# A change to a kernel

A Trainium2 kernel in Tile for eight cores. Each change is traced through the code before it is run; then its result is given, and at the end why.

## The inputs

From the reference program:

~~~python
D_MODEL = 2048
BATCH = 1
SEQ = 256
DEPTH = 2
SSD_HEADS = 32
SSD_HEAD_DIM = 64
SSD_WIDTH = SSD_HEADS * SSD_HEAD_DIM
SSD_STATE = 128
SSD_GROUPS = 4
SSD_CONV = 4
SSD_CHUNK = 128
SSD_CONV_DIM = SSD_WIDTH + 2 * SSD_GROUPS * SSD_STATE
DT_MIN = 0.001
DT_MAX = 0.1
SB_HEADS = 16
SB_HEAD_DIM = 128
SB_WIDTH = SB_HEADS * SB_HEAD_DIM
SB_BLOCK = 128
IN_DIM = SSD_WIDTH + SSD_CONV_DIM + SSD_HEADS + 3 * SB_WIDTH
MIX_WIDTH = SSD_WIDTH + SB_WIDTH
POOL_WINDOWS = (2, 4, 8, 16)
POOL_GROUP = D_MODEL // len(POOL_WINDOWS)
D_FF = 4 * D_MODEL
EPS = 1e-6
kernel_name = 'hybrid_ssd_stickbreak_pool_trunk'
_drawn_inputs = setup_float32
def setup_float32(seed: int = 0) -> dict:
    key = jax.random.key(0)
    ks = jax.random.split(key, 20)
    ne = (DEPTH + 1) // 2
    no = DEPTH // 2
    f32 = jnp.float32
    def normal(k, shape, s):
        return jax.random.normal(k, shape, f32) * s
    def gain(k, shape):
        return 1.0 + 0.02 * jax.random.normal(k, shape, f32)
    dt0 = jnp.exp(jax.random.uniform(ks[5], (ne, SSD_HEADS), f32, math.log(DT_MIN), math.log(DT_MAX)))
    return {
        'x': normal(ks[0], (BATCH, SEQ, D_MODEL), 1.0),
        'hyb_norm': gain(ks[1], (ne, D_MODEL)),
        'hyb_w_in': normal(ks[2], (ne, D_MODEL, IN_DIM), D_MODEL ** -0.5),
        'ssd_conv_w': normal(ks[3], (ne, SSD_CONV, SSD_CONV_DIM), SSD_CONV ** -0.5),
        'ssd_conv_b': normal(ks[4], (ne, SSD_CONV_DIM), 0.02),
        'ssd_dt_bias': dt0 + jnp.log(-jnp.expm1(-dt0)),
        'ssd_a_log': jnp.log(jax.random.uniform(ks[6], (ne, SSD_HEADS), f32, 1.0, 16.0)),
        'ssd_d': 1.0 + 0.1 * jax.random.normal(ks[7], (ne, SSD_HEADS), f32),
        'ssd_out_norm': gain(ks[8], (ne, SSD_WIDTH)),
        'sb_q_norm': gain(ks[9], (ne, SB_HEAD_DIM)),
        'sb_k_norm': gain(ks[10], (ne, SB_HEAD_DIM)),
        'hyb_w_out': normal(ks[11], (ne, MIX_WIDTH, D_MODEL), MIX_WIDTH ** -0.5),
        'pool_norm': gain(ks[12], (no, D_MODEL)),
        'pool_w': normal(ks[13], (no, len(POOL_WINDOWS), POOL_GROUP, POOL_GROUP), POOL_GROUP ** -0.5),
        'pool_b': normal(ks[14], (no, D_MODEL), 0.02),
        'pool_scale': gain(ks[15], (no, D_MODEL)),
        'mlp_norm': gain(ks[16], (DEPTH, D_MODEL)),
        'mlp_w_up': normal(ks[17], (DEPTH, D_MODEL, D_FF), D_MODEL ** -0.5),
        'mlp_w_down': normal(ks[18], (DEPTH, D_FF, D_MODEL), D_FF ** -0.5),
    }
def setup_float32(seed=0):
    import zlib
    import numpy as np
    out = dict(_drawn_inputs(seed))
    spreads = {}
    factors = {'ssd_conv_b': 3.349,
     'ssd_out_norm': 4.717,
     'sb_q_norm': 8.0,
     'sb_k_norm': 21.883,
     'pool_norm': 19.87,
     'pool_b': 15.188,
     'pool_scale': 17.9,
     'mlp_norm': 2.772}
    for name, (base, spread) in spreads.items():
        noise = np.random.default_rng([zlib.crc32(name.encode()), seed]).standard_normal(out[name].shape)
        drawn = base * np.exp(spread * noise) if base else spread * noise
        out[name] = __import__('jax').numpy.asarray(drawn.astype(out[name].dtype))
    for name, factor in factors.items():
        out[name] = (out[name] * factor).astype(out[name].dtype)
    return out
def setup_inputs():
    return {k: jnp.asarray(v).astype(jnp.bfloat16) for k, v in setup_float32(0).items()}
~~~

## The kernel

This version passes the check below.

~~~python
import ml_dtypes
import numpy as np
from concourse import bass, mybir
from concourse.replica_groups import get_hbm_peer
ALL = ("core_a", "core_b", "hbm")
GR = [list(range(8))]
BF = mybir.dt.bfloat16
F32 = mybir.dt.float32
ACT = mybir.ActivationFunctionType
OP = mybir.AluOpType
EPS = 1e-6
SYNC = mybir.DependencyInfo(mybir.DependencyClass.Sync, mybir.DependencyReason.DATA)
D = 2048
def input_shard_spec():
    return {
        "mlp_norm": (None, ALL),
        "pool_norm": (None, ALL),
        "pool_b": (None, ALL),
        "pool_scale": (None, ALL),
        "ssd_out_norm": (None, ALL),
        "ssd_dt_bias": (None, ALL),
        "ssd_a_log": (None, ALL),
        "ssd_d": (None, ALL),
        "pool_w": (None, ("core_a", "core_b"), None, "hbm"),
        "mlp_w_up": (None, None, ALL),
    }
def const_tables():
    i = np.arange(128)
    ident = np.eye(128)
    uinc = (i[:, None] <= i[None, :]) * 1.0
    ustr = (i[:, None] < i[None, :]) * 1.0
    lstr = (i[:, None] > i[None, :]) * 1.0
    ones = np.ones((128, 128))
    neg = -1e30 * (i[:, None] >= i[None, :])
    c = np.concatenate([ident, uinc, ones, uinc, neg, lstr], axis=1)
    pool = np.zeros((4, 128, 3, 128))
    for g, win in enumerate((2, 4, 8, 16)):
        t, tp = i[:, None], i[None, :]
        band = (t <= tp) & (t > tp - win)
        pool[g, :, 0, :] = band / np.minimum(tp + 1, win) - ident
        pool[g, :, 1, :] = band / win - ident
        pool[g, :, 2, :] = ((t - 128) > tp - win) / win
    b = ml_dtypes.bfloat16
    return c.astype(b), pool.reshape(4, 128, 384).astype(b)
def kernel(tc, ins, outs):
    nc = tc.nc
    V, S, G, T = nc.vector, nc.scalar, nc.gpsimd, nc.tensor
    cst_np, pool_np = const_tables()
    cst_d = nc.inline_tensor(cst_np, name="cst_tab")
    pool_d = nc.inline_tensor(pool_np, name="pool_tab")
    import contextlib
    with contextlib.ExitStack() as es:
        wp = es.enter_context(tc.tile_pool(name="wp", bufs=1))
        cp = es.enter_context(tc.tile_pool(name="cp", bufs=1))
        tp = es.enter_context(tc.tile_pool(name="tp", bufs=2))
        mx_es = contextlib.ExitStack()
        mp = mx_es.enter_context(tc.tile_pool(name="mp", bufs=1))
        mt = mx_es.enter_context(tc.tile_pool(name="mt", bufs=2))
        ps_dn = es.enter_context(tc.psum_pool(name="ps_dn", bufs=4))
        ps_up = es.enter_context(tc.psum_pool(name="ps_up", bufs=2))
        ps_ms = es.enter_context(tc.psum_pool(name="ps_ms", bufs=2))
        S.preload_act_table_set("natural_log_exp_and_others")
        def mc(name, shape, dt):
            return mp.tile(shape, dt, name=name)
        def ct(name, shape, dt):
            return cp.tile(shape, dt, name=name)
        es.enter_context(tc.manual_schedule())
        x = ins["x"]
        w_in = ins["hyb_w_in"]
        cst = ct("cst", [128, 768], BF)
        rows_h = mc("rows_h", [16, 128], BF)
        rows_c = mc("rows_c", [15, 128], BF)
        rows_s = mc("rows_s", [10, 128], BF)
        sml = mc("sml", [128, 12], BF)
        xt = [tp.tile([128, D], BF, name="allx_m") for h in range(2)]
        for q in range(2):
            for h in range(2):
                nc.sync.dma_start(
                    out=xt[h][:, q * 1024 : q * 1024 + 1024], in_=x[0, h * 128 : (h + 1) * 128, q * 1024 : q * 1024 + 1024]
                )
        nc.scalar.dma_start(out=cst[:, 0:128], in_=cst_d[:, 0:128])
        nc.scalar.dma_start(out=rows_h[:], in_=ins["hyb_norm"][0, :].rearrange("(a b) -> a b", b=128))
        ident, uinc, ones = cst[:, 0:128], cst[:, 128:256], cst[:, 256:384]
        mask3 = cst[:, 128:512]
        neg, lstr = cst[:, 512:640], cst[:, 640:768]
        sp = nc.sync.partition_id()
        ap_ = nc.scalar.partition_id()
        gp = nc.gpsimd.partition_id()
        vp = V.partition_id()
        par = V.snap(vp % 2)
        hist = []
        def wload(out, in_, flight=4, after=None):
            d = nc.sync.dma_start(out=out, in_=in_)
            if after is not None:
                tc.add_manual_dep(d.ins, after.ins.name, SYNC, reason="exchange first")
            if len(hist) >= flight:
                tc.add_manual_dep(d.ins, hist[-flight].ins.name, SYNC, reason="few in flight")
            hist.append(d)
        def wcols(start, n):
            return w_in[0, :, bass.ds(start, n)].rearrange("(k p) c -> p k c", p=128)
        w_xbc = wp.tile([128, 16, 512], BF, name="w_xbc")
        w_vz = wp.tile([128, 16, 512], BF, name="w_vz")
        w_v, w_z = w_vz[:, :, 0:256], w_vz[:, :, 256:512]
        w_bc, w_dt = w_xbc[:, :, 256:384], w_xbc[:, :, 384:388]
        w_qk = wp.tile([128, 16, 512], BF, name="w_qk")
        def load_in(dst, start, n):
            src = wcols(start, n)
            for k in range(0, 16, 4):
                wload(dst[:, k : k + 4, :], src[:, k : k + 4, :], 4)
        def load_bc(dst, start, n):
            src = wcols(start, n)
            for k in range(0, 16, 8):
                wload(dst[:, k : k + 8, :], src[:, k : k + 8, :], 4)
        load_in(w_xbc[:, :, 0:256], sp * 256 + 2048, 256)
        load_bc(w_bc, (sp // 2) * 128 + (sp % 2) * 512 + 4096, 128)
        wload(w_dt, wcols(sp * 4 + 5120, 4), 4)
        load_in(w_qk[:, :, 0:256], sp * 256 + 5152, 256)
        load_in(w_z, sp * 256, 256)
        load_in(w_qk[:, :, 256:512], sp * 256 + 7200, 256)
        load_in(w_v, sp * 256 + 9248, 256)
        cw, cb = ins["ssd_conv_w"], ins["ssd_conv_b"]
        rows2 = lambda ap: ap.rearrange("(a b) -> a b", b=128)
        abc = (ap_ // 2) * 128 + (ap_ % 2) * 512 + 2048
        gbc = (gp // 2) * 128 + (gp % 2) * 512 + 2048
        nc.scalar.dma_start(out=rows_c[0:4, :], in_=cw[0, :, bass.ds(ap_ * 256, 128)])
        nc.scalar.dma_start(out=rows_c[4:8, :], in_=cw[0, :, bass.ds(ap_ * 256 + 128, 128)])
        nc.scalar.dma_start(out=rows_c[8:12, :], in_=cw[0, :, bass.ds(abc, 128)])
        nc.gpsimd.dma_start(out=rows_c[12:14, :], in_=rows2(cb[0, bass.ds(gp * 256, 256)]))
        nc.gpsimd.dma_start(out=rows_c[14:15, :], in_=rows2(cb[0, bass.ds(gbc, 128)]))
        nc.scalar.dma_start(out=cst[:, 128:768], in_=cst_d[:, 128:768])
        nc.gpsimd.dma_start(out=sml[:, 0:4], in_=ins["ssd_dt_bias"][0, :].partition_broadcast(128))
        nc.gpsimd.dma_start(out=sml[:, 4:8], in_=ins["ssd_a_log"][0, :].partition_broadcast(128))
        nc.gpsimd.dma_start(out=sml[:, 8:12], in_=ins["ssd_d"][0, :].partition_broadcast(128))
        for r, n, ap in (
            (0, 2, ins["ssd_out_norm"][0, :]), (2, 1, ins["sb_q_norm"][0, :]), (3, 1, ins["sb_k_norm"][0, :]),
            (4, 2, ins["mlp_norm"][0, :]), (6, 2, ins["mlp_norm"][1, :]), (8, 2, ins["pool_norm"][0, :]),
        ):
            nc.gpsimd.dma_start(out=rows_s[r : r + n, :], in_=rows2(ap))
        ones_f = mc("ones_f", [128, 128], F32)
        V.memset(ones_f[:], 1.0)
        w_up, w_dn = [[None] * 2, [None] * 2], [None] * 2
        pending = []
        def load_up(layer, q, pool, name):
            src = ins["mlp_w_up"][layer].rearrange("(k p) c -> p k c", p=128)
            def piece(k, **kw):
                if k == 0:
                    w_up[layer][q] = pool.tile([128, 16, 512], BF, name=name)
                wload(w_up[layer][q][:, k : k + 2, :], src[:, k : k + 2, q * 512 : q * 512 + 512], **kw)
            pending.extend((piece, k) for k in range(0, 16, 2))
        def load_dn0(q, pool, name):
            src = ins["mlp_w_down"][0, bass.ds(sp * 1024 + q * 512, 512), :].rearrange("(k p) c -> p k c", p=128)
            def piece(kn, **kw):
                n, k = kn // 4, kn % 4
                if kn == 0:
                    w_dn[q] = pool.tile([128, 4, D], BF, name=name)
                wload(w_dn[q][:, k, n * 1024 : n * 1024 + 1024], src[:, k, n * 1024 : n * 1024 + 1024], **kw)
            pending.extend((piece, k) for k in range(8))
        def release(n, after=None, flight=3):
            for _ in range(min(n, len(pending))):
                fn, k = pending.pop(0)
                fn(k, after=after, flight=flight)
        w_out = wp.tile([128, 32, 256], BF, name="w_out")
        wo = ins["hyb_w_out"][0, :, bass.ds(sp * 256, 256)].rearrange("(k p) c -> p k c", p=128)
        for k in range(0, 32, 4):
            wload(w_out[:, k : k + 4, :], wo[:, k : k + 4, :])
        xo = ct("xo", [128, 2, 256], BF)
        wload(xo[:], x[0, :, bass.ds(sp * 256, 256)].rearrange("(h p) c -> p h c", p=128))
        load_up(0, 0, wp, "w_up0a")
        load_up(0, 1, wp, "w_up0b")
        release(6, flight=4)
        def inv_sqrt(out, in_):
            S.activation(out=out, in_=in_, func=ACT.Ln)
            S.activation(out=out, in_=out, func=ACT.Exp, scale=-0.5)
        def gather(dst, src, pat="R p f -> S p R f"):
            with tc.collective(replica_groups=GR, shared_outs=[dst], sems=1) as cc:
                (r,) = cc.sems
                inc = cc.remote_dma_broadcast_einops(dst, src, remote_sem=r, repeat=pat)
                cc.wait_inc(r, inc, acquire=[dst])
        def gathers(pairs):
            with tc.collective(replica_groups=GR, shared_outs=[d for d, _ in pairs], sems=len(pairs)) as cc:
                incs = [
                    cc.remote_dma_broadcast_einops(d, s_, remote_sem=r, repeat="R p f -> S p R f")
                    for (d, s_), r in zip(pairs, cc.sems)
                ]
                for (d, _), r, inc in zip(pairs, cc.sems, incs):
                    cc.wait_inc(r, inc, acquire=[d])
        class Block:
            def __init__(self, pairs, extra=0):
                self.pairs = [list(p) for p in pairs]
                self.es = contextlib.ExitStack()
                self.cc = self.es.enter_context(
                    tc.collective(replica_groups=GR, shared_outs=[p[0] for p in pairs], sems=len(pairs) + extra)
                )
                self.sems = list(self.cc.sems)
                self.incs = [None] * len(pairs)
            def send_free(self, i, j, src):
                self.incs[i] = self.cc.remote_dma_broadcast_einops(
                    self.pairs[i][0], src, remote_sem=self.sems[i], repeat="R p f -> S p R f", local_sem=self.sems[j]
                )
            def settle(self, j, src):
                self.cc.wait_inc(
                    self.sems[j], nc.gpsimd.remote_dma_broadcast_local_sem_inc, acquire_for_writing=[src],
                    block_collective=True,
                )
            def send(self, i, src=None, **pattern):
                dst, s0 = self.pairs[i]
                pattern = pattern or {"repeat": "R p f -> S p R f"}
                self.incs[i] = self.cc.remote_dma_broadcast_einops(
                    dst, s0 if src is None else src, remote_sem=self.sems[i], **pattern
                )
            def sibling(self, i, src, j=None):
                own = {} if j is None else {"local_sem": self.sems[j]}
                for arm in tc.SwitchCoreId([mybir.EngineType.Pool], n=128):
                    peer = get_hbm_peer(arm.pa)
                    self.cc.remote_dma(
                        self.pairs[i][0], src, remote_sem=self.sems[i], pid=peer.peer_pid,
                        routing_id=peer.peer_routing_id, dma_engine_mask=peer.peer_dma_mask, **own,
                    )
                    if own:
                        self.cc.wait_inc(
                            self.sems[j], peer.peer_dma_mask.bit_count(), acquire_for_writing=[src], block_collective=True
                        )
                    self.incs[i] = peer.peer_dma_mask.bit_count()
            def exchange(self, i, src):
                self.send(i, src, rearrange="R p S f -> S p R f")
            def wait(self, i):
                self.cc.wait_inc(self.sems[i], self.incs[i], acquire=[self.pairs[i][0]])
            def close(self):
                self.es.close()
        junk = ct("junk", [128, 256], BF)
        junk2 = tp.tile([128, 8, 256], BF, name="po")
        ss4 = mc("ss4", [128, 2, 2], F32)
        g_ps = ps_ms.tile([128, 16], BF, name="ms")
        T.transpose(g_ps[:], rows_h[:], ident[0:16, 0:16])
        g_h = mc("g_h", [128, 16], F32)
        V.tensor_copy(g_h[:], g_ps[:])
        hT = mc("hT", [128, 16, 256], BF)
        eps_c = mc("eps_c", [128, 1], F32)
        V.memset(eps_c[:], EPS)
        xp = mc("xp", [128, 3, 260], BF)
        V.memset(xp[:, :, 0:4], 0.0)
        def xpose(q, h, n_dve):
            tr = ps_dn.tile([128, 8, 128], BF, name="dn")
            for j in range(8):
                k = q * 8 + j
                T.transpose(tr[:, j, :], xt[h][:, k * 128 : (k + 1) * 128], ident)
            V.tensor_tensor(
                out=hT[:, q * 8 : q * 8 + n_dve, h * 128 : (h + 1) * 128], in0=tr[:, 0:n_dve, :],
                in1=g_h[:, q * 8 : q * 8 + n_dve].unsqueeze(2).to_broadcast([128, n_dve, 128]), op=OP.mult,
            )
            for j in range(n_dve, 8):
                S.activation(
                    out=hT[:, q * 8 + j, h * 128 : (h + 1) * 128], in_=tr[:, j, :], func=ACT.Copy,
                    scale=g_h[:, q * 8 + j : q * 8 + j + 1],
                )
        for q in range(2):
            for h in range(2):
                S.activation(
                    out=junk2[:, 0:4, :].rearrange("p a b -> p (a b)"), in_=xt[h][:, q * 1024 : q * 1024 + 1024],
                    func=ACT.Square, accum_out=ss4[:, q, h : h + 1],
                )
        xpose(0, 0, 8)
        xpose(0, 1, 8)
        xpose(1, 0, 8)
        xpose(1, 1, 5)
        def proj_t(ps, w, ks=range(16)):
            for k in ks:
                T.matmul(ps, lhsT=w[:, k, :], rhs=hT[:, k, :], start=(k == 0), stop=(k == 15))
        def proj(ps, w, h, ks=range(16)):
            for k in ks:
                T.matmul(ps, lhsT=hT[:, k, h * 128 : h * 128 + 128], rhs=w[:, k, :], start=(k == 0), stop=(k == 15))
        px = [ps_up.tile([128, 256], F32, name="up") for _ in range(2)]
        w_x = [w_xbc[:, :, 0:128], w_xbc[:, :, 128:256]]
        proj_t(px[0][:], w_x[0], range(8))
        proj_t(px[1][:], w_x[1], range(8))
        rx = mc("rx", [128, 2], F32)
        V.tensor_tensor(out=rx[:], in0=ss4[:, 0, :], in1=ss4[:, 1, :], op=OP.add)
        V.tensor_scalar(out=rx[:], in0=rx[:], scalar1=1.0 / D, scalar2=EPS, op0=OP.mult, op1=OP.add)
        inv_sqrt(rx[:], rx[:])
        def row_bcast(dst_ps, col):
            for h in range(2):
                df = mt.tile([128, 128], F32, name="dg_f")
                V.tensor_scalar(out=df[:], in0=ident, scalar1=col[:, h : h + 1], scalar2=None, op0=OP.mult)
                T.matmul(dst_ps[:, h * 128 : (h + 1) * 128], lhsT=ones_f[:], rhs=df[:], start=True, stop=True)
        vr_ps = ps_ms.tile([128, 15], BF, name="ms")
        T.transpose(vr_ps[:], rows_c[:], ident[0:15, 0:15])
        vcc = mc("vcc", [128, 15], F32)
        V.tensor_copy(vcc[:], vr_ps[:])
        dgc = tp.tile([128, 12, 128], BF, name="rv")
        def conv_diag(b):
            for j in range(4 * b, 4 * b + 4):
                V.tensor_scalar(out=dgc[:, j, :], in0=ident, scalar1=vcc[:, j : j + 1], scalar2=None, op0=OP.mult)
        conv_diag(0)
        for b in range(2):
            proj_t(px[b][:], w_x[b], range(8, 16))
        rxb_ps = ps_ms.tile([128, 256], F32, name="ms")
        row_bcast(rxb_ps, rx)
        rxb = mc("rxb", [128, 256], F32)
        S.copy(rxb[:], rxb_ps[:])
        conv_diag(1)
        V.tensor_tensor(out=xp[:, 0, 4:260], in0=px[0][:], in1=rxb[:], op=OP.mult)
        V.tensor_tensor(out=xp[:, 1, 4:260], in0=px[1][:], in1=rxb[:], op=OP.mult)
        conv_diag(2)
        def conv(ps, b):
            for tap in range(4):
                T.matmul(
                    ps, lhsT=dgc[:, 4 * b + tap, :], rhs=xp[:, b, 1 + tap : 257 + tap], start=(tap == 0), stop=(tap == 3)
                )
        def sig_act(out, in_):
            S.activation(out=out, in_=in_, func=ACT.Exp, scale=-1.0)
            S.activation(out=out, in_=out, func=ACT.Ln, bias=1.0)
            S.activation(out=out, in_=out, func=ACT.Exp, scale=-1.0)
        pbc = ps_ms.tile([128, 256], F32, name="ms")
        proj_t(pbc[:], w_bc)
        xh = mc("xh", [128, 2, 256], F32)
        pxc = []
        for b in range(2):
            pxc.append(ps_dn.tile([128, 256], F32, name="dn"))
            conv(pxc[b][:], b)
        V.tensor_tensor(out=xp[:, 2, 4:260], in0=pbc[:], in1=rxb[:], op=OP.mult)
        for b in range(2):
            V.tensor_scalar(
                out=xh[:, b, :], in0=pxc[b][:], scalar1=vcc[:, 12 + b : 13 + b], scalar2=-80.0, op0=OP.add, op1=OP.max
            )
        xe = mc("xe", [128, 2, 256], F32)
        sig_act(xe[:], xh[:])
        dps = ps_ms.tile([128, 2, 4], F32, name="ms")
        for h in range(2):
            proj(dps[:, h, :], w_dt, h)
        pbc_c = ps_dn.tile([128, 256], F32, name="dn")
        conv(pbc_c[:], 2)
        smf = mc("smf", [128, 12], F32)
        V.tensor_copy(smf[:], sml[:])
        nega = mc("nega", [128, 4], F32)
        S.activation(out=nega[:], in_=smf[:, 4:8], func=ACT.Exp)
        dtr = mc("dtr", [128, 2, 4], F32)
        for h in range(2):
            V.scalar_tensor_tensor(
                out=dtr[:, h, :], in0=dps[:, h, :], scalar=rx[:, h : h + 1], in1=smf[:, 0:4], op0=OP.mult, op1=OP.add
            )
        dta = mc("dta", [128, 2, 4], F32)
        dt = mc("dt", [128, 2, 4], F32)
        da = mc("da", [128, 2, 4], F32)
        S.activation(out=dta[:], in_=dtr[:], func=ACT.Abs)
        S.activation(out=dta[:], in_=dta[:], func=ACT.Exp, scale=-1.0)
        S.activation(out=dta[:], in_=dta[:], func=ACT.Ln, bias=1.0)
        bh = mc("bh", [128, 256], F32)
        V.tensor_scalar(out=bh[:], in0=pbc_c[:], scalar1=vcc[:, 14:15], scalar2=-80.0, op0=OP.add, op1=OP.max)
        be = mc("be", [128, 256], F32)
        sig_act(be[:], bh[:])
        xc = mc("xc", [128, 2, 256], BF)
        V.tensor_tensor(out=xc[:], in0=xe[:], in1=xh[:], op=OP.mult)
        def up_tile():
            return ps_up.tile([128, 256], F32, name="up")
        qkT = mc("qkT", [128, 2, 2, 256], BF)
        def qk_a(ps):
            t = mt.tile([128, 256], F32, name="qk_t")
            V.tensor_tensor(out=t[:], in0=ps, in1=rxb[:], op=OP.mult)
            sq = mt.tile([128, 256], BF, name="qk_sq")
            S.activation(out=sq[:], in_=t[:], func=ACT.Square)
            return t, sq
        def qk_b(sq):
            sp_ = ps_ms.tile([128, 256], F32, name="ms")
            T.matmul(sp_[:], lhsT=ones, rhs=sq[:], start=True, stop=True)
            r = mt.tile([128, 256], F32, name="qk_r")
            S.activation(out=r[:], in_=sp_[:], func=ACT.Ln, scale=1.0 / 128, bias=eps_c[:])
            S.activation(out=r[:], in_=r[:], func=ACT.Exp, scale=-0.5)
            return r
        def qk_c(t, r, i, a):
            V.scalar_tensor_tensor(
                out=qkT[:, i, a, :], in0=t[:], scalar=qn[:, i : i + 1], in1=r[:], op0=OP.mult, op1=OP.mult
            )
        E = mc("E", [128, 3, 512], BF)
        Lh = mc("Lh", [128, 2, 4, 128], BF)
        Dh = mc("Dh", [128, 4, 128], BF)
        def seg(i, sb, lb):
            sg = ps_dn.tile([128, 4, 128], F32, name="dn")
            for h in range(4):
                if sb == lb:
                    T.matmul(sg[:, h, :], lhsT=Lh[:, sb, h, :], rhs=uinc, start=True, stop=True)
                else:
                    T.matmul(sg[:, h, :], lhsT=Lh[:, 0, h, :], rhs=ones, start=True, stop=False)
                    T.matmul(sg[:, h, :], lhsT=Dh[:, h, :], rhs=uinc, start=False, stop=True)
            S.activation(out=E[:, i, :], in_=sg[:].rearrange("p a b -> p (a b)"), func=ACT.Exp)
        pq = [None] * 2
        pq[0] = up_tile()
        proj_t(pq[0][:], w_qk[:, :, 0:128])
        V.scalar_tensor_tensor(out=dt[:], in0=dtr[:], scalar=0.0, in1=dta[:], op0=OP.max, op1=OP.add)
        V.scalar_tensor_tensor(
            out=da[:], in0=dt[:], scalar=-1.0, in1=nega[:].unsqueeze(1).to_broadcast([128, 2, 4]), op0=OP.mult, op1=OP.mult
        )
        for h in range(4):
            V.tensor_scalar(out=Lh[:, 0, h, :], in0=lstr, scalar1=da[:, 0, h : h + 1], scalar2=None, op0=OP.mult)
        tq0, sq0 = qk_a(pq[0][:])
        pq[1] = up_tile()
        proj_t(pq[1][:], w_qk[:, :, 128:256], range(8))
        xtp = ps_dn.tile([128, 2, 2, 128], BF, name="dn")
        for c in range(2):
            for b in range(2):
                T.transpose(xtp[:, c, b, :], xc[:, b, c * 128 : c * 128 + 128], ident)
        proj_t(pq[1][:], w_qk[:, :, 128:256], range(8, 16))
        bcs = mc("bcs", [128, 256], BF)
        V.tensor_tensor(out=bcs[:], in0=be[:], in1=bh[:], op=OP.mult)
        gsa = [tp.tile([128, 8, 258], BF, name="allx_m") for _ in range(2)]
        bsib = mc("bsib", [128, 256], BF)
        am = [tp.tile([128, 8, 256], BF, name="po") for h in range(2)]
        al1 = [tp.tile([128, 8, 258], BF, name="rv") for h in range(2)]
        bb = Block(
            [(bsib[:], None)] + [(gsa[h][:].bitcast(F32), None) for h in range(2)] + [(am[h][:], None) for h in range(2)]
            + [(al1[h][:].bitcast(F32), None) for h in range(2)]
        )
        bb.sibling(0, bcs[:])
        bb.wait(0)
        seg(0, 0, 0)
        rq0 = qk_b(sq0)
        for h in range(4):
            V.tensor_scalar(out=Dh[:, h, :], in0=ones, scalar1=da[:, 1, h : h + 1], scalar2=None, op0=OP.mult)
        tq1, sq1 = qk_a(pq[1][:])
        vr2_ps = ps_ms.tile([128, 10], BF, name="ms")
        T.transpose(vr2_ps[:], rows_s[:], ident[0:10, 0:10])
        vc = ct("vc", [128, 10], F32)
        V.tensor_copy(vc[:], vr2_ps[:])
        qn = mc("qn", [128, 2], F32)
        V.tensor_scalar(out=qn[:, 0:1], in0=vc[:, 2:3], scalar1=128 ** -0.5, scalar2=None, op0=OP.mult)
        V.tensor_copy(qn[:, 1:2], vc[:, 3:4])
        pz = [None] * 2
        pz[0] = up_tile()
        proj_t(pz[0][:], w_z[:, :, 0:128], range(8))
        seg(1, 0, 1)
        for h in range(4):
            V.tensor_scalar(out=Lh[:, 1, h, :], in0=lstr, scalar1=da[:, 1, h : h + 1], scalar2=None, op0=OP.mult)
        qk_c(tq0, rq0, 0, 0)
        rq1 = qk_b(sq1)
        xdt = mc("xdt", [128, 2, 256], BF)
        for c in range(2):
            V.tensor_tensor(
                out=xdt[:, c, :].rearrange("p (a b) -> p a b", a=4),
                in0=xtp[:, c, :, :].rearrange("p a (q b) -> p (a q) b", q=2),
                in1=dt[:, c, :].unsqueeze(2).to_broadcast([128, 4, 64]), op=OP.mult,
            )
        proj_t(pz[0][:], w_z[:, :, 0:128], range(8, 16))
        zr = [mc(f"zr{b}", [128, 256], F32) for b in range(2)]
        ze = [mc(f"ze{b}", [128, 256], F32) for b in range(2)]
        def gate_z(b):
            V.tensor_tensor(out=zr[b][:], in0=pz[b][:], in1=rxb[:], op=OP.mult)
            V.tensor_scalar(out=zr[b][:], in0=zr[b][:], scalar1=-80.0, scalar2=None, op0=OP.max)
            sig_act(ze[b][:], zr[b][:])
        seg(2, 1, 1)
        bc = mc("bc", [128, 2, 256], BF)
        V.tensor_copy(bc[:, bass.ds(par, 1), :], bcs[:].unsqueeze(1))
        V.tensor_copy(bc[:, bass.ds(1 - par, 1), :], bsib[:].unsqueeze(1))
        gate_z(0)
        qk_c(tq1, rq1, 0, 1)
        pz[1] = up_tile()
        proj_t(pz[1][:], w_z[:, :, 128:256], range(8))
        cbp = ps_dn.tile([128, 3, 128], F32, name="dn")
        T.matmul(cbp[:, 0:2, :].rearrange("p a b -> p (a b)"), lhsT=bc[:, 0, 0:128], rhs=bc[:, 1, :], start=True, stop=True)
        T.matmul(cbp[:, 2, :], lhsT=bc[:, 0, 128:256], rhs=bc[:, 1, 128:256], start=True, stop=True)
        cbm = mc("cbm", [128, 3, 128], BF)
        V.tensor_tensor(
            out=cbm[:].rearrange("p a b -> p (a b)"), in0=cbp[:].rearrange("p a b -> p (a b)"), in1=mask3, op=OP.mult
        )
        W = mc("W", [128, 3, 4, 128], BF)
        for i in range(3):
            V.tensor_tensor(
                out=W[:, i, :, :], in0=E[:, i, :].rearrange("p (a b) -> p a b", a=4),
                in1=cbm[:, i, :].unsqueeze(1).to_broadcast([128, 4, 128]), op=OP.mult,
            )
        proj_t(pz[1][:], w_z[:, :, 128:256], range(8, 16))
        gate_z(1)
        dcol = mc("dcol", [128, 2], F32)
        for b in range(2):
            for q in range(2):
                V.tensor_copy(
                    dcol[q * 64 : q * 64 + 64, b : b + 1], smf[q * 64 : q * 64 + 64, 8 + 2 * b + q : 9 + 2 * b + q]
                )
        pk = [None] * 2
        pk[0] = up_tile()
        proj_t(pk[0][:], w_qk[:, :, 256:384], range(8))
        yp = [ps_dn.tile([128, 256], F32, name="dn") for _ in range(2)]
        y1 = [mc(f"y1_{b}", [128, 256], F32) for b in range(2)]
        gsq = mc("gsq", [128, 2, 256], BF)
        for b in range(2):
            for h in range(2 * b, 2 * b + 2):
                q = (h % 2) * 64
                hs = slice(h * 64, h * 64 + 64)
                T.matmul(yp[b][q : q + 64, 0:128], lhsT=xdt[:, 0, hs], rhs=W[:, 0, h, :], start=True, stop=True)
                T.matmul(yp[b][q : q + 64, 128:256], lhsT=xdt[:, 0, hs], rhs=W[:, 1, h, :], start=True, stop=False)
                T.matmul(yp[b][q : q + 64, 128:256], lhsT=xdt[:, 1, hs], rhs=W[:, 2, h, :], start=False, stop=True)
            V.scalar_tensor_tensor(
                out=y1[b][:], in0=xc[:, b, :], scalar=dcol[:, b : b + 1], in1=yp[b][:], op0=OP.mult, op1=OP.add
            )
            V.tensor_tensor(out=y1[b][:], in0=y1[b][:], in1=zr[b][:], op=OP.mult)
        proj_t(pk[0][:], w_qk[:, :, 256:384], range(8, 16))
        tk0, sk0 = qk_a(pk[0][:])
        gx = mc("gx", [128, 2, 258], BF)
        for b in range(2):
            V.tensor_tensor(out=y1[b][:], in0=y1[b][:], in1=ze[b][:], op=OP.mult)
            S.activation(out=gsq[:, b, :], in_=y1[b][:], func=ACT.Square)
        pk[1] = up_tile()
        proj_t(pk[1][:], w_qk[:, :, 384:512], range(8))
        proj_t(pk[1][:], w_qk[:, :, 384:512], range(8, 16))
        rk0 = qk_b(sk0)
        gss_ps = ps_ms.tile([128, 2], F32, name="ms")
        for c in range(2):
            for b in range(2):
                T.matmul(
                    gss_ps[:, c : c + 1], lhsT=gsq[:, b, c * 128 : c * 128 + 128], rhs=ones[:, 0:1],
                    start=(b == 0), stop=(b == 1),
                )
        tk1, sk1 = qk_a(pk[1][:])
        qk_c(tk0, rk0, 1, 0)
        for b in range(2):
            V.tensor_scalar(
                out=gx[:, :, b * 128 : b * 128 + 128], in0=y1[b][:].rearrange("p (h t) -> p h t", h=2),
                scalar1=vc[:, b : b + 1], scalar2=None, op0=OP.mult,
            )
        for h in range(2):
            V.tensor_copy(gx[:, h, 256:258].bitcast(F32), gss_ps[:, h : h + 1])
        for h in range(2):
            bb.send(1 + h, gx[:, h, :].bitcast(F32))
        release(3, after=bb.cc.last_trigger, flight=4)
        for h in range(2):
            bb.wait(1 + h)
        def scores(cols, blocks):
            zp = ps_dn.tile([128, cols], F32, name="dn")
            for c, kb, qb, diag in blocks:
                for a in range(2):
                    o = zp[:, c + a * 128 : c + a * 128 + 128]
                    T.matmul(
                        o, lhsT=qkT[:, 1, a, kb * 128 : kb * 128 + 128], rhs=qkT[:, 0, a, qb * 128 : qb * 128 + 128],
                        start=True, stop=not diag,
                    )
                    if diag:
                        T.matmul(o, lhsT=ident, rhs=neg, start=False, stop=True)
            return zp
        def softplus_act(zp, cols):
            l = mt.tile([128, cols], F32, name=f"sp_l{cols}", bufs=1)
            S.activation(out=l[:], in_=zp[:], func=ACT.Abs)
            S.activation(out=l[:], in_=l[:], func=ACT.Exp, scale=-1.0)
            S.activation(out=l[:], in_=l[:], func=ACT.Ln, bias=1.0)
            return l
        def softplus_s(zp, l, cols):
            s = mt.tile([128, cols], BF, name=f"sp_s{cols}", bufs=1)
            V.scalar_tensor_tensor(out=s[:], in0=zp[:], scalar=0.0, in1=l[:], op0=OP.max, op1=OP.add)
            return s
        def softplus_l(zp, l):
            V.scalar_tensor_tensor(out=l[:], in0=zp[:], scalar=0.0, in1=l[:], op0=OP.min, op1=OP.subtract)
        def weights(l, bt, cols):
            V.tensor_sub(l[:], l[:], bt[:])
            w = mt.tile([128, cols], BF, name=f"sp_w{cols}", bufs=1)
            S.activation(out=w[:], in_=l[:], func=ACT.Exp)
            return w
        vb = mc("vb", [128, 2, 256], BF)
        pv = [None] * 2
        pv[0] = up_tile()
        proj(pv[0][:], w_v, 0, range(8))
        rk1 = qk_b(sk1)
        proj(pv[0][:], w_v, 0, range(8, 16))
        qk_c(tk1, rk1, 1, 1)
        S.activation(out=vb[:, 0, :], in_=pv[0][:], func=ACT.Copy, scale=rx[:, 0:1])
        pv[1] = up_tile()
        proj(pv[1][:], w_v, 1, range(4))
        zA = scores(256, [(0, 0, 0, True)])
        zB = scores(512, [(0, 0, 1, False), (256, 1, 1, True)])
        lA = softplus_act(zA, 256)
        lB = softplus_act(zB, 512)
        proj(pv[1][:], w_v, 1, range(4, 16))
        sA = softplus_s(zA, lA, 256)
        softplus_l(zA, lA)
        btA = ps_ms.tile([128, 256], F32, name="ms")
        T.matmul(btA[:], lhsT=lstr, rhs=sA[:], start=True, stop=True)
        wA = weights(lA, btA, 256)
        V.tensor_scalar(out=vb[:, 1, :], in0=pv[1][:], scalar1=rx[:, 1:2], scalar2=None, op0=OP.mult)
        sB = softplus_s(zB, lB, 512)
        softplus_l(zB, lB)
        sout = [None] * 2
        def out_ssd(h, groups):
            sout[h] = sout[h] or [ps_dn.tile([128, 2, 256], F32, name="dn") for _ in range(2)]
            for g in groups:
                for k in range(4 * g, 4 * g + 4):
                    T.matmul(
                        sout[h][g // 2][:, g % 2, :],
                        lhsT=gsa[h][:, k // 2, (k % 2) * 128 : (k % 2) * 128 + 128],
                        rhs=w_out[:, k, :], start=(k % 4 == 0), stop=(k % 4 == 3),
                    )
        def out_acc(h):
            acc[h] = ct(f"x1_{h}", [128, 256], F32)
            for g in range(4):
                V.scalar_tensor_tensor(
                    out=acc[h][:], in0=sout[h][g // 2][:, g % 2, :], scalar=gr[:, g, h : h + 1],
                    in1=acc[h][:] if g else xo[:, h, :], op0=OP.mult, op1=OP.add,
                )
        acc = [None] * 2
        mA = [ct(f"mA{h}", [128, 256], BF) for h in range(2)]
        out_ssd(0, range(3))
        avA = ps_ms.tile([128, 256], F32, name="ms")
        for a in range(2):
            T.matmul(
                avA[:, a * 128 : a * 128 + 128], lhsT=vb[:, 0, a * 128 : a * 128 + 128], rhs=wA[:, a * 128 : a * 128 + 128],
                start=True, stop=True,
            )
        S.copy(mA[0][:], avA[:])
        bb.send(3, mA[0][:])
        bb.wait(3)
        release(2, after=bb.cc.last_trigger, flight=4)
        btB = ps_ms.tile([128, 512], F32, name="ms")
        T.matmul(btB[:, 0:256], lhsT=lstr, rhs=sB[:, 0:256], start=True, stop=False)
        T.matmul(btB[:, 0:256], lhsT=ones, rhs=sB[:, 256:512], start=False, stop=True)
        T.matmul(btB[:, 256:512], lhsT=lstr, rhs=sB[:, 256:512], start=True, stop=True)
        wB = weights(lB, btB, 512)
        gr = ct("gr", [128, 4, 2], F32)
        for h in range(2):
            gs = gsa[h][:, :, 256:258].bitcast(F32).rearrange("p (g c) o -> p g (c o)", c=2)
            V.tensor_tensor(out=gr[:, :, h], in0=gs[:, :, 0], in1=gs[:, :, 1], op=OP.add)
        V.tensor_scalar(out=gr[:], in0=gr[:], scalar1=1.0 / 512, scalar2=EPS, op0=OP.mult, op1=OP.add)
        inv_sqrt(gr[:], gr[:])
        out_ssd(0, range(3, 4))
        out_ssd(1, range(2))
        avB = ps_ms.tile([128, 256], F32, name="ms")
        for a in range(2):
            o, vs = avB[:, a * 128 : a * 128 + 128], slice(a * 128, a * 128 + 128)
            T.matmul(o, lhsT=vb[:, 0, vs], rhs=wB[:, vs], start=True, stop=False)
            T.matmul(o, lhsT=vb[:, 1, vs], rhs=wB[:, 256 + a * 128 : 384 + a * 128], start=False, stop=True)
        S.copy(mA[1][:], avB[:])
        bb.send(4, mA[1][:])
        bb.wait(4)
        release(1, after=bb.cc.last_trigger, flight=4)
        out_acc(0)
        def out_attn(h):
            ps = ps_up.tile([128, 256], F32, name="up")
            for k in range(16):
                T.matmul(
                    ps[:], lhsT=am[h][:, k // 2, (k % 2) * 128 : (k % 2) * 128 + 128], rhs=w_out[:, 16 + k, :],
                    start=(k == 0), stop=(k == 15),
                )
            return ps
        def evac(banks):
            po = tp.tile([128, 8, 256], BF, name="po")
            pof = po[:].rearrange("p a b -> p (a b)")
            for n in range(4):
                o = pof[:, n * 512 : n * 512 + 512]
                if n % 2 == 0:
                    V.tensor_copy(o, banks[n][:])
                else:
                    S.copy(o, banks[n][:])
            return po
        def fold(rv):
            for n in (4, 2, 1):
                V.tensor_tensor(out=rv[:, 0:n, :], in0=rv[:, 0:n, :], in1=rv[:, n : 2 * n, :], op=OP.add)
            return rv[:, 0, :]
        def prep_norm(tag, h, xb, gcol):
            tr = ps_ms.tile([128, 2, 128], BF, name="ms")
            for j in range(2):
                T.transpose(tr[:, j, :], xb[:, j * 128 : j * 128 + 128], ident)
            xg = ct(f"xg_{tag}{h}", [128, 258], BF)
            S.activation(out=junk[:, 0:256], in_=xb[:], func=ACT.Square, accum_out=xg[:, 256:258].bitcast(F32))
            V.tensor_tensor(
                out=xg[:, 0:256].rearrange("p (a b) -> p a b", a=2), in0=tr[:],
                in1=vc[:, gcol : gcol + 2].unsqueeze(2).to_broadcast([128, 2, 128]), op=OP.mult,
            )
            return xg
        def send_x2(h, blk, i):
            tr = ps_ms.tile([128, 2, 128], BF, name="ms")
            for j in range(2):
                T.transpose(tr[:, j, :], x2b[h][:, j * 128 : j * 128 + 128], ident)
            ssp = ct(f"ssp{h}", [128, 1], F32)
            S.activation(out=junk[:, 0:256], in_=x2b[h][:], func=ACT.Square, accum_out=ssp[:])
            xgp[h] = ct(f"xg_p{h}", [128, 256], BF)
            V.tensor_tensor(
                out=xgp[h][:].rearrange("p (a b) -> p a b", a=2), in0=tr[:],
                in1=vc[:, 8:10].unsqueeze(2).to_broadcast([128, 2, 128]), op=OP.mult,
            )
            blk.send_free(i + 1, 11 + h, ssp[:])
            blk.sibling(i, xgp[h][:], 13 + h)
            blk.settle(11 + h, ssp[:])
        xgp = [None] * 2
        def mean_sq(tag, h, allx):
            tot = ct(f"tot_{tag}{h}", [128, 1], F32)
            V.reduce_sum(out=tot[:], in_=allx[:, :, 256:258].bitcast(F32).rearrange("p a b -> p (a b)"), axis=mybir.AxisListType.X)
            V.tensor_scalar(out=tot[:], in0=tot[:], scalar1=1.0 / D, scalar2=EPS, op0=OP.mult, op1=OP.add)
            return tot
        def up_blocks(layer, allx, u, f0, nf, hook):
            pu = ps_up.tile([128, nf, 128], F32, name="up")
            for f in range(f0, f0 + nf):
                hook(f)
                for k in range(16):
                    mm = T.matmul(
                        pu[:, f - f0, :], lhsT=w_up[layer][f // 4][:, k, (f % 4) * 128 : (f % 4) * 128 + 128],
                        rhs=allx[:, k // 2, (k % 2) * 128 : (k % 2) * 128 + 128], start=(k == 0), stop=(k == 15),
                    )
            hook(("e", f0))
            r = tp.tile([128, 4, 128], BF, name="r")
            S.activation(out=r[:, 0:nf, :], in_=pu[:], func=ACT.Relu)
            V.tensor_tensor(out=u[:, f0 : f0 + nf, :], in0=r[:, 0:nf, :], in1=r[:, 0:nf, :], op=OP.mult)
        def hooked(hooks):
            def hook(i):
                for fn in hooks.get(i, ()):
                    fn()
            return hook
        def down0(banks, u, g, hook):
            for n in range(4):
                hook(g * 4 + n)
                for k in range(g * 4, g * 4 + 4):
                    T.matmul(
                        banks[n][:], lhsT=u[:, k, :], rhs=w_dn[g][:, k % 4, n * 512 : n * 512 + 512],
                        start=(k == 0), stop=(k == 7),
                    )
        def u_tile():
            return tp.tile([128, 8, 128], BF, name="u")
        def dn_banks():
            return [ps_dn.tile([128, 512], F32, name="dn") for _ in range(4)]
        x2, x3 = [None] * 2, [None] * 2
        x1 = acc
        al3, tot1, tot3, red, zb = ([None] * 2 for _ in range(5))
        xsib = [ct(f"xsib{h}", [128, 256], BF) for h in range(2)]
        ssa = [ct(f"ssa{h}", [128, 8, 1], F32) for h in range(2)]
        w_pl = wp.tile([128, 4, 256], BF, name="w_pl")
        mtab = ct("mtab", [128, 384], BF)
        plb = ct("plb", [128, 2, 256], BF)
        bsc = ct("bsc", [128, 256], F32)
        def load_pool():
            srcs = [
                (w_pl[:, 0:2, :], ins["pool_w"][0, 0, bass.ds((sp % 2) * 256, 256), :].rearrange("(k p) c -> p k c", p=128)),
                (w_pl[:, 2:4, :], ins["pool_w"][0, 0, bass.ds(256 - (sp % 2) * 256, 256), :].rearrange("(k p) c -> p k c", p=128)),
                (mtab[:], pool_d[bass.ds(sp // 2, 1), :, :].rearrange("a p s -> (a p) s")),
                (plb[:, 0, :], ins["pool_b"][0, :].partition_broadcast(128)),
                (plb[:, 1, :], ins["pool_scale"][0, :].partition_broadcast(128)),
            ]
            pending.extend(((lambda i, **kw: wload(*srcs[i], **kw)), i) for i in range(5))
        mx_es.close()
        dp = es.enter_context(tc.tile_pool(name="dp", bufs=1))
        w_d1 = [dp.tile([128, 4, 8, 256], BF, name="w_dn1"), None]
        def load_dn1():
            src = ins["mlp_w_down"][1, :, bass.ds(sp * 256, 256)].rearrange("(r f p) c -> p f r c", f=8, p=128)
            def piece(i, **kw):
                f, r = i // 2, (i % 2) * 4
                if i == 8:
                    w_d1[1] = wp.tile([128, 4, 8, 256], BF, name="w_up0a")
                wload(w_d1[f // 4][:, f % 4, r : r + 4, :], src[:, f, r : r + 4, :], **kw)
            pending.extend((piece, i) for i in range(16))
        def late_loads():
            load_dn0(0, wp, "w_xbc")
            load_dn0(1, wp, "w_vz")
            load_pool()
            load_up(1, 0, wp, "w_qk")
            load_up(1, 1, wp, "w_out")
            load_dn1()
        def after_mixer(h, ps):
            xb = ct(f"x1b{h}", [128, 256], BF)
            V.tensor_add(xb[:], acc[h][:], ps[:])
            xg = prep_norm("a", h, xb, 4)
            bb.send(5 + h, xg[:].bitcast(F32))
            bb.wait(5 + h)
            V.tensor_add(acc[h][:], acc[h][:], ps[:])
        late_loads()
        pa = out_attn(0)
        out_ssd(1, range(2, 3))
        after_mixer(0, pa)
        release(4, after=bb.cc.last_trigger, flight=6)
        release(25, flight=4)
        out_ssd(1, range(3, 4))
        release(12)
        release(4, flight=2)
        out_acc(1)
        pa1 = out_attn(1)
        def resid_mlp0(h):
            x2[h] = ct(f"x2_{h}", [128, 256], F32)
            V.scalar_tensor_tensor(out=x2[h][:], in0=red[h][:, 0, :], scalar=ris[h][:], in1=x1[h][:], op0=OP.mult, op1=OP.add)
            if h == 0:
                V.tensor_tensor(out=bsc[:], in0=plb[:, 0, :], in1=plb[:, 1, :], op=OP.mult)
            V.tensor_add(x2[h][:], x2[h][:], bsc[:])
        x2b, ris = [None] * 2, [None] * 2
        def fold_mlp0(h):
            ris[h] = ct(f"ri1_{h}", [128, 1], F32)
            V.reciprocal(ris[h][:], tot1[h][:])
            r = fold(red[h])
            x2b[h] = ct(f"x2b{h}", [128, 256], BF)
            V.scalar_tensor_tensor(out=x2b[h][:], in0=r, scalar=ris[h][:], in1=x1[h][:], op0=OP.mult, op1=OP.add)
        rp = [None] * 2
        def pool_r(h):
            rr = ct(f"tot_p{h}", [128, 1], F32)
            V.reduce_sum(out=rr[:], in_=ssa[h][:].rearrange("p a b -> p (a b)"), axis=mybir.AxisListType.X)
            V.tensor_scalar(out=rr[:], in0=rr[:], scalar1=1.0 / D, scalar2=EPS, op0=OP.mult, op1=OP.add)
            inv_sqrt(rr[:], rr[:])
            rp[h] = rr
        def pool_z(h):
            zps = ps_ms.tile([128, 256], F32, name="ms")
            for k in range(4):
                x = (xgp[h], xsib[h])[k // 2]
                T.matmul(
                    zps[:], lhsT=x[:, (k % 2) * 128 : (k % 2) * 128 + 128], rhs=w_pl[:, k, :],
                    start=(k == 0), stop=(k == 3),
                )
            zb[h] = ct(f"zb{h}", [128, 256], BF)
            V.scalar_tensor_tensor(out=zb[h][:], in0=zps[:], scalar=rp[h][:], in1=plb[:, 1, :], op0=OP.mult, op1=OP.mult)
        def pool_y(h):
            yp2 = ps_ms.tile([128, 256], F32, name="ms")
            T.matmul(yp2[:], lhsT=mtab[:, h * 128 : h * 128 + 128], rhs=zb[h][:], start=True, stop=(h == 0))
            if h == 1:
                T.matmul(yp2[:], lhsT=mtab[:, 256:384], rhs=zb[0][:], start=False, stop=True)
            x3b[h] = ct(f"x3b{h}", [128, 256], BF)
            V.tensor_add(x3b[h][:], yp2[:], x2[h][:])
            yps[h] = yp2
        x3b, yps = [None] * 2, [None] * 2
        uA = u_tile()
        up_blocks(0, al1[0], uA, 0, 4, hooked({1: [lambda: after_mixer(1, pa1)]}))
        bb.close()
        up_blocks(0, al1[0], uA, 4, 4, hooked({}))
        for h in range(2):
            tot1[h] = mean_sq("a", h, al1[h])
        for h in range(2):
            red[h] = tp.tile([128, 8, 256], BF, name="allx_m")
        al3[0] = tp.tile([128, 8, 258], BF, name="rv")
        al3[1] = dp.tile([128, 8, 258], BF, name="allx_p", bufs=2)
        PA, PB = ((0, 2), (2, 2), (4, 4)), ((0, 4), (4, 4))
        def hidden(ua, pieces):
            return [ua[:, f0 * 1024 : (f0 + nf) * 1024].rearrange("p (r f) -> p r f", r=8) for f0, nf in pieces]
        va = hidden(dp.tile([128, 8192], BF, name="u_a"), PA)
        dsts = []
        for h in range(2):
            dsts += [red[h][:], xsib[h][:], ssa[h][:], al3[h][:].bitcast(F32)]
        banksA = dn_banks()
        down0(banksA, uA, 0, hooked({}))
        ca = Block([(d, None) for d in dsts + va], 4)
        uB = u_tile()
        up_blocks(0, al1[1], uB, 0, 2, hooked({}))
        down0(banksA, uA, 1, hooked({}))
        po0 = evac(banksA)
        ca.exchange(0, po0[:])
        ca.wait(0)
        def chain_p(h):
            send_x2(h, ca, 4 * h + 1)
            if h == 1:
                release(2, after=ca.cc.last_trigger, flight=4)
            resid_mlp0(h)
            ca.wait(4 * h + 1)
            ca.wait(4 * h + 2)
        def chain_c(h):
            ca.send(4 * h + 3, prep_norm("c", h, x3b[h], 6)[:].bitcast(F32))
            ca.wait(4 * h + 3)
            x3[h] = ct(f"x3_{h}", [128, 256], F32)
            V.tensor_add(x3[h][:], yps[h][:], x2[h][:])
            if h == 1:
                release(8, after=ca.cc.last_trigger, flight=8)
        hk = hooked({("e", 2): [lambda: fold_mlp0(0)]})
        up_blocks(0, al1[1], uB, 2, 4, hk)
        up_blocks(0, al1[1], uB, 6, 2, hk)
        chain_p(0)
        banksB = dn_banks()
        hk = hooked({2: [lambda: pool_r(0), lambda: pool_z(0)], 3: [lambda: pool_y(0)], 4: [lambda: chain_c(0)]})
        down0(banksB, uB, 0, hk)
        down0(banksB, uB, 1, hk)
        po1 = evac(banksB)
        ca.exchange(4, po1[:])
        ca.wait(4)
        def up1(allx, pieces, hooks, sends):
            hook = hooked(hooks)
            u = u_tile()
            for (f0, nf), send in zip(pieces, sends):
                up_blocks(1, allx, u, f0, nf, hook)
                send(u[:, f0 : f0 + nf, :].rearrange("p f t -> p (f t)"))
        def down1(ps, pieces, views, blocks, hooks):
            hook = hooked(hooks)
            for f in blocks:
                f0, d = next((f0, d) for (f0, nf), d in zip(pieces, views) if f0 <= f < f0 + nf)
                for r in range(8):
                    hook((f, r))
                    T.matmul(
                        ps[:], lhsT=d[:, r, (f - f0) * 128 : (f - f0) * 128 + 128], rhs=w_d1[f // 4][:, f % 4, r, :],
                        start=(f == 0 and r == 0), stop=(f == 7 and r == 7),
                    )
        def finish(h, ps):
            ri = ct(f"ri3_{h}", [128, 1], F32)
            V.reciprocal(ri[:], tot3[h][:])
            x4 = ct(f"x4_{h}", [128, 256], BF)
            V.scalar_tensor_tensor(out=x4[:], in0=ps[:], scalar=ri[:], in1=x3[h][:], op0=OP.mult, op1=OP.add)
            fin = dp.tile([128, 8, 256], BF, name="allx_p", bufs=2)
            gather(fin[:], x4[:])
            nc.sync.dma_start(out=outs[0][0, h * 128 : (h + 1) * 128, :], in_=fin[:].rearrange("p a b -> p (a b)"))
        held = []
        def send_a(i):
            def send(u):
                ca.send(8 + i, u)
                ca.wait(8 + i)
            return send
        up1(al3[0], PA, {2: [lambda: fold_mlp0(1)], 5: [lambda: chain_p(1), lambda: send_a(1)(held[0]), lambda: release(2, after=ca.cc.last_trigger, flight=4)], ("e", 4): [lambda: pool_r(1)]}, [send_a(0), held.append, held.append])
        psA = ps_dn.tile([128, 256], F32, name="dn")
        down1(psA, PA, va, range(4), {(0, 0): [lambda: pool_z(1)], (0, 6): [lambda: pool_y(1)], (1, 4): [lambda: chain_c(1), lambda: send_a(2)(held[1])]})
        tot3[0] = mean_sq("c", 0, al3[0])
        ca.close()
        vb_ = hidden(wp.tile([128, 8192], BF, name="w_up0b"), PB)
        cb1 = Block([(d, None) for d in vb_])
        up1(al3[1], PB, {}, [lambda u: cb1.send(0, u), lambda u: cb1.send(1, u)])
        cb1.wait(0)
        cb1.wait(1)
        cb1.close()
        tot3[1] = mean_sq("c", 1, al3[1])
        psB = ps_dn.tile([128, 256], F32, name="dn")
        down1(psA, PA, va, range(4, 8), {})
        finish(0, psA)
        down1(psB, PB, vb_, range(8), {})
        finish(1, psB)
~~~

## The check

Each version is built for the chip and then run in the instruction-level simulator with its race detector on. The run must end, and the outputs must be finite and agree with the reference within bounds. A version can fail by a data race, a semaphore race, a deadlock, NaN or inf, wrong values, a read of memory that it has not written, or a refusal by the build. The simulator fills memory that was never written with NaN and refuses most reads of bytes that still belong to an earlier tile. Tile gives a tile its slot at its first write; tiles of one tag take their slots in the order in which the code first writes them, while other ready work may be reordered; a deadlock over slots is found when the kernel is built.

## Change 1, to the kernel above

~~~diff
--- before.py
+++ after.py
@@ -761,7 +761,8 @@
         release(25, flight=4)
         out_ssd(1, range(3, 4))
         release(12)
-        release(4, flight=2)
+        release(2, flight=2)
+        release(2, flight=3)
         out_acc(1)
         pa1 = out_attn(1)
         def resid_mlp0(h):
@@ -884,9 +885,9 @@
                 ca.send(8 + i, u)
                 ca.wait(8 + i)
             return send
-        up1(al3[0], PA, {2: [lambda: fold_mlp0(1)], 5: [lambda: chain_p(1), lambda: send_a(1)(held[0]), lambda: release(2, after=ca.cc.last_trigger, flight=4)], ("e", 4): [lambda: pool_r(1)]}, [send_a(0), held.append, held.append])
+        up1(al3[0], PA, {2: [lambda: fold_mlp0(1)], 5: [lambda: chain_p(1)], ("e", 4): [lambda: pool_r(1)]}, [send_a(0), send_a(1), held.append])
         psA = ps_dn.tile([128, 256], F32, name="dn")
-        down1(psA, PA, va, range(4), {(0, 0): [lambda: pool_z(1)], (0, 6): [lambda: pool_y(1)], (1, 4): [lambda: chain_c(1), lambda: send_a(2)(held[1])]})
+        down1(psA, PA, va, range(4), {(0, 0): [lambda: pool_z(1)], (0, 6): [lambda: pool_y(1)], (1, 4): [lambda: chain_c(1), lambda: send_a(2)(held[0])]})
         tot3[0] = mean_sq("c", 0, al3[0])
         ca.close()
         vb_ = hidden(wp.tile([128, 8192], BF, name="w_up0b"), PB)
~~~

### Trace

1. The diff, in order.
 - `release(4, flight=2)` becomes `release(2, flight=2)` and `release(2, flight=3)`. This touches the `pending` list, `hist`, and loads on the sync queue.
 - In `up1(al3[0], PA, ...)`, hook 5 loses `send_a(1)(held[0])` and `release(2, ...)`. The second sender becomes `send_a(1)`. This touches `ca` index 9, view `va[1]`, and `pending`.
 - In `down1`, `held[1]` becomes `held[0]`.

2. Early split. Both forms pop four entries. Under `flight=3` the third and fourth loads wait on `hist[-3]` rather than `hist[-2]`. That bounds queued loads and orders no data, because each piece writes its own slice. The trn2 queue model does not make such loads depend on one another. This hunk closes.

3. `held`. Before, `held` took u pieces 1 and 2. Now `send_a(1)` consumes piece 1 directly and only piece 2 (f0=4, nf=4) is appended, as `held[0]`. `send_a(2)(held[0])` therefore sends 4*128 = 512 columns into `va[2]`, whose shape is [128, 8, 512]. The index exists when down1 runs at (1, 4), since up1 has already returned. The shapes match.

4. Order of the index-9 send. Does sending before `chain_p(1)` break anything? `up_blocks(1, ..., 2, 2, hook)` writes `u[:, 2:4, :]` with `V.tensor_tensor`, and then `send_a(1)` runs `ca.send(9, u)` and `ca.wait(9)`. Its source is complete under Tile's tracking. `ca.sems[9]` belongs to pair 9 alone; the local semaphores 12 and 14 used by `chain_p(1)` are different. All eight cores run the same order: send 8, send 9, then chain_p(1). No core waits for an increment that a peer issues only after a later wait. This suspicion closes.

5. The removed `release(2, ...)`. Does every pending load still get popped? Counts:
 - `load_up(0, 0)` and `load_up(0, 1)` put in 8+8 = 16. `release(6)` leaves 10; `release(3)` leaves 7; `release(2)` leaves 5; `release(1)` leaves 4.
 - `late_loads` adds 8+8 (dn0), 5 (pool), 8+8 (up layer 1), 16 (dn1) = 53, for 57 in all.
 - `release(4)` in the mixer tail leaves 53. `release(25)` takes dn0, pool and four of up(1,0), leaving 28. `release(12)` leaves 16, exactly dn1's pieces.
 - The split releases take dn1 pieces 0 to 3, leaving 12.
 - `chain_p(1)` calls `release(2, ...)`: pieces 4, 5.
 - The removed hook call formerly took 6, 7.
 - `chain_c(1)` calls `release(8, ...)`: formerly 8 to 15, now 6 to 13.
 Two entries, i = 14 and 15, stay in `pending`. No later line calls `release`.

6. What the pieces in between do. Pieces 6 and 7 are f = 3 and now arrive at hook (1, 4), before the f = 3 matmuls are written in `down1`, so Tile sees writer before reader. Piece 8 is inside 6..13, so `w_d1[1]` is created and is not None. Pieces 8 to 13 cover f = 4, 5, 6.

7. What 14 and 15 were to write: f = 14//2 = 7, r = 0 and 4, that is `w_d1[1][:, 3, 0:4, :]` and `w_d1[1][:, 3, 4:8, :]`. The tile is [128, 4, 8, 256] BF, 16384 bytes per partition; the last quarter, bytes 12288 to 16383, has no writer.

8. The reader. `down1(psA, PA, va, range(4, 8), {})` reaches f = 7 and, for r = 0 to 7, uses `rhs=w_d1[f // 4][:, f % 4, r, :]`, which is `w_d1[1][:, 3, r, :]`. `down1(psB, PB, vb_, range(8), {})` reads it again. The tile has tag `"w_up0a"` in `wp` with bufs=1, so it sits in the slot of layer 0's `w_up[0][0]`, of [128, 16, 512] BF and the same 16384 bytes. Those bytes still hold that earlier tile's up weights.

9. Weighing. The sends, shapes and semaphores hold. The load count does not: 10 pops remain for 12 entries, on every schedule. The first f = 7 matmul into `psA` reads bytes of the new tile that nothing wrote under its name and that still belong to the old `w_up0a`. The check refuses such a read before any output value is compared. The forecast is a refused read of another tile's data.

Verdict before the run: it reads memory that it has not written, or goes out of bounds (chance of passing: 2 in 100).

### Result

The version read memory that it had not written, or went out of bounds.

~~~text
concourse.bass_interp.WorkerFailure: Worker process crashed during simulation: 1 (exit code 1), 2 (exit code 1), 3 (exit code 1), 5 (exit code 1), 6 (exit code 1), 7 (exit code 1), 8 (exit code 1)
Worker 1 raised RuntimeError: Attempt to read data for sbuf tensor w_up0a_2250 (id: 153) accessed memory that's potentially conflicting with
- w_up0a_196 (line 147, id: 19)
(The other workers' errors are in this exception's `raised`, and on stderr.)
~~~

## Trying a fix

Steps 5 to 8 found it. `w_up0a_2250` (id 153) is `w_d1[1]`, left without pieces 14 and 15; `w_up0a_196` (id 19) is layer 0's up tile on the same slot. The dropped `release(2, ...)` in hook 5 has to return, without the deferred send.

~~~diff
--- before.py
+++ after.py
@@ -886,5 +886,5 @@
                 ca.wait(8 + i)
             return send
-        up1(al3[0], PA, {2: [lambda: fold_mlp0(1)], 5: [lambda: chain_p(1)], ("e", 4): [lambda: pool_r(1)]}, [send_a(0), send_a(1), held.append])
+        up1(al3[0], PA, {2: [lambda: fold_mlp0(1)], 5: [lambda: chain_p(1), lambda: release(2, after=ca.cc.last_trigger, flight=4)], ("e", 4): [lambda: pool_r(1)]}, [send_a(0), send_a(1), held.append])
         psA = ps_dn.tile([128, 256], F32, name="dn")
         down1(psA, PA, va, range(4), {(0, 0): [lambda: pool_z(1)], (0, 6): [lambda: pool_y(1)], (1, 4): [lambda: chain_c(1), lambda: send_a(2)(held[0])]})
~~~

After the four early pops the 12 remaining entries are taken as 2, 2 and 8, so pieces 14 and 15 fill the last quarter before the f = 7 matmuls are written. The restored loads now follow the last trigger of `chain_p(1)`, the same one its own release uses, instead of the send at index 9. The remaining risk is a fault in the earlier send that the refused read hid; its source, view and semaphore look sound, so a pass is likely. Chance of passing: 90 in 100.

The patched version passed the check.

The run confirms that loading all 16 `dn1` pieces clears the refused read, with the early index-9 send kept; it was not run on a chip. The patch cures the fault and gives up only the dropped release in hook 5. `release(10, ...)` in `chain_c(1)` would also balance the count. The split with `flight=3` was not tested alone, so that hunk is not proven by itself.

## Why change 1 failed

The deciding rule comes from the check and the message: most reads of bytes that still belong to an earlier tile are refused, this matmul's read among them. Creating the tile on piece 8 does not fill it; each slice needs its own piece. Before the change the pops after `release(12)` were 4, 2, 2 and 8, exactly the 16 pieces, and only that sum protected the f = 7 reads. A chip would be harmed too: by the code, nothing there would supply those weights, so the down projection would use stale layer 0 weights (not run).

The trace in hindsight. The right cause was reached. Steps 5 and 7 decided it, and both hold: one gives the shortfall of two pops, the other maps the leftover pieces to slices. The counts recount correctly, as do the tile size of 16384 bytes and the last quarter from 12288. The message bears out the shared slot of step 8, and the patched version, which restores the two pops and keeps the earlier send, bears out steps 3 and 4 as far as the check reaches.

To carry over. When an edit moves or removes a call that pops a shared queue of loads, add up every remaining pop against the entries pushed, and map any leftover entries to the slices that a later read expects.
